# A change to a kernel

A Trainium2 kernel in raw Bass. Each change is traced through the code before it is run; then its result is given, and at the end why.

## The inputs

From the reference program:

~~~python
D_MODEL = 1024
BATCH = 1
SEQ = 1024
DEPTH = 2
DEC_BATCH = 8
DEC_SEQ = 1
PAST_LEN = 1024
PAGE_SIZE = 128
N_A_LAYERS = DEPTH // 2
N_B_LAYERS = DEPTH - N_A_LAYERS
MIX_W = 3 * D_MODEL // 4
MEM_W = D_MODEL - MIX_W
HEAD_DIM = 64
MEM_HEADS = MEM_W // HEAD_DIM
MEM_TOKENS = 256
MLSTM_HEADS = 4
MLSTM_DH = MIX_W // MLSTM_HEADS
MLSTM_CHUNK = 64
NSA_HEADS = MIX_W // HEAD_DIM
NSA_KV_HEADS = 2
NSA_GROUP = NSA_HEADS // NSA_KV_HEADS
CMP_LEN = 32
CMP_STRIDE = 16
CMP_HIDDEN = 128
SLC_BLOCK = 64
N_SELECT = 8
WINDOW = 512
WIN_QBLOCK = 128
SLC_QBLOCK = 64
REL_BUCKETS = 32
REL_MAX_EXACT = 16
REL_MAX_DIST = 128
D_FF = -(-(8 * D_MODEL) // (3 * 256)) * 256
A_COLS = 4 * MIX_W + 2 * MLSTM_HEADS + MEM_W
B_COLS = MIX_W + 3 * NSA_HEADS + MEM_W
KV_COLS = 3 * 2 * NSA_KV_HEADS * HEAD_DIM
EPS = 1e-6
NEG = -1e30
FORCED = 1e6
kernel_name = 'yoco_mlstm_nsa_decode_step'
~~~

The reference program's inputs, by name, type and shape:

~~~text
x_prompt: float32 [1, 1024, 1024]
x_sample: float32 [8, 1, 1024]
state_mlstm_c: float32 [1, 8, 4, 192, 192]
state_mlstm_n: float32 [1, 8, 4, 192]
state_mlstm_m: float32 [1, 8, 4]
cache_mem_kv: float32 [2, 8, 256, 2, 4, 64]
cache_cmp_kv: float32 [80, 128, 2, 2, 64]
cache_slc_kv: float32 [80, 128, 2, 2, 64]
cache_win_kv: float32 [8, 512, 2, 2, 64]
page_table: int32 [8, 8]
mem_prompt: float32 [1, 256, 1024]
g_mix: float32 [2, 1024]
w_in_a: float32 [1, 1024, 3336]
b_if: float32 [1, 8]
g_hnorm: float32 [1, 192]
w_in_b: float32 [1, 1024, 1060]
g_q: float32 [1, 64]
b_gate: float32 [1, 36]
rel_table: float32 [32, 12]
g_kv: float32 [1024]
w_kv: float32 [1024, 768]
g_k_slc: float32 [64]
g_k_win: float32 [64]
g_k_cmp: float32 [64]
cmp_pos: float32 [32, 2, 64]
cmp_w1: float32 [2, 32, 64, 128]
cmp_b1: float32 [2, 128]
cmp_w2: float32 [2, 128, 64]
cmp_b2: float32 [2, 64]
w_mem_kv: float32 [2, 1024, 512]
g_mem_k: float32 [2, 64]
g_mem_q: float32 [2, 64]
w_out: float32 [2, 1024, 1024]
g_ffn: float32 [2, 1024]
w_gu: float32 [2, 1024, 5632]
w_down: float32 [2, 2816, 1024]
~~~

## The kernel

This version passes the check below. Parts that the changes do not touch are left out, as marked.

~~~python
from contextlib import ExitStack
import concourse.bass as bass
from concourse import mybir
import numpy as np
F32 = mybir.dt.float32
F32R = mybir.dt.float32r
I32 = mybir.dt.int32
ALU = mybir.AluOpType
ACT = mybir.ActivationFunctionType
AX = mybir.AxisListType.X
P = 128
DM = 1024
SEQ = 1024
NB = 8
N = SEQ + NB
KC = DM // P
CH = N // 3
MIX = 768
HD = 64
MH = 4
DH = MIX // MH
MEM = 256
NH = 12
FF = 2816
FT = FF // P
FCUT = [0, 8, 15, 22]
EPS = 1e-6
NEG = -1e30
NT = SEQ // P
# ... lines 30 to 32 left out
    cols, at = [], 0
# ... lines 34 to 42 left out
    blk = np.zeros((P, P))
# ... lines 44 to 66 left out
def constants2():
    cols, at = [], 0
# ... lines 69 to 87 left out
    R = NB * NH
# ... lines 89 to 100 left out
    at = np.arange(len(d))
# ... lines 102 to 111 left out
def step(nc, A, O, stop=99):
    with ExitStack() as ctx:
        top = [(nc.sbuf_base + 63) // 64 * 64]
        def place(name, shape, dt=F32, at=None):
            size = 4 * int(np.prod(shape[1:]))
            where = top[0] if at is None else at
            if at is None:
                top[0] += (size + 63) // 64 * 64
            return nc.alloc_sbuf_tensor_at(name, list(shape), dt, offset=where)
        def sem(name):
            return ctx.enter_context(nc.semaphore(name))
# ... lines 123 to 127 left out
        w_hi_at = top[0]
# ... lines 129 to 139 left out
        mix = place("mix", [P, KC, N], at=arena)
        a2 = arena + 4 * KC * N
# ... lines 142 to 156 left out
        ps = ctx.enter_context(nc.psum_tensor("ps", [P, 8, 512], F32))
        def C(name, rows=P, lo=0, n=None):
            at, r, w = _C[name]
            return con[0:rows, at + lo:at + (w if n is None else lo + n)]
# ... lines 161 to 441 left out
        wk_at = w_hi_at - 8 * DM
# ... lines 443 to 476 left out
            def turned(i, T, slot):
                for half in range(2):
                    dve.wait_ge(v_tr, 2 * i + half + 1)
                    for p0, n, h, c0 in v_heads(i):
                        ins = dve.tensor_copy(
                            v_ext[:, 4 * half:4 * half + 4, h, c0:c0 + n],
                            ps[:, 6 + half, :].rearrange("p (s d) -> p s d", s=4)[:, :, p0:p0 + n])
                    ins.then_inc(v_cp, 1)
# ... lines 485 to 520 left out
        at = [wk_at + 8 * N]
# ... lines 522 to 595 left out
            dve.tensor_scalar(dg[:, :], C("ident", 4, 0, 4), R2[0:4, SEQ - 1:SEQ], None, ALU.mult)
# ... lines 597 to 612 left out
        for n_, (h_, c_, s_) in enumerate(units):
# ... lines 614 to 790 left out
        at[0] = wk_at
# ... lines 792 to 883 left out
        def samples_dve(dve):
# ... lines 885 to 920 left out
            X = MH * NB
# ... lines 922 to 996 left out
            def turn(i):
                pe.wait_ge(ma_n, base + i + 1)
                if i:
                    pe.wait_ge(ma_c, 2 * (base + i))
                if i < NT:
                    for h in range(MH):
                        for m in range(2):
                            mm = pe.transpose(ps[:, 4 + h // 2, ((h % 2) * 2 + m) * P:((h % 2) * 2 + m + 1) * P],
                                              ma_p[:, i % 2, h, m * P:(m + 1) * P], C("ident"))
                else:
                    for m in range(2):
                        mm = pe.transpose(ps[:, 4 + m, 0:32], ma_p[0:32, i % 2, 0, m * P:(m + 1) * P], C("ident", 32, 0, 32))
                mm.then_inc(ma_t, 1)
# ... lines 1010 to 1037 left out
        def attend_act(act, l):
            base = l * U
            def exps(i):
                act.wait_ge(ma_m, base + i + 1)
                if i >= 2:
                    act.wait_ge(ma_t, base + i - 1)
                rows, hs = (P, MH) if i < NT else (32, 1)
                for h in range(hs):
                    c = (h % 2) * 2 + h // 2
                    ins = act.activation(ma_p[0:rows, i % 2, h, :], ps[0:rows, 2 * (i % 2) + h % 2, (h // 2) * MEM:(h // 2 + 1) * MEM],
                                         ACT.Exp, bias=ma_f[0:rows, 1, i % 2, c:c + 1], scale=0.125,
                                         accum_out=ma_f[0:rows, 2, i % 2, c:c + 1])
                ins.then_inc(ma_e, 1)
            def turned(i):
                act.wait_ge(ma_t, base + i + 1)
                if i:
                    act.wait_ge(ma_pv, base + i)
                n = P if i < NT else 32
                t = 4 if i < NT else 1
                act.activation(ma_pt[:, 0:t, 0:n], ps[:, 4, 0:t * n].rearrange("p (m t) -> p m t", m=t),
                               ACT.Copy).then_inc(ma_c, 1)
            def outputs(i):
# ... lines 1060 to 1063 left out
                else:
                    for h in range(MH):
                        p0, j = 64 * (h % 2), h // 2
                        ins = act.activation(mix[p0:p0 + 64, 6 + j, SEQ:N],
# ... lines 1068 to 1080 left out
        def attend_dve(dve, l):
# ... lines 1082 to 1090 left out
            def maxes(i):
                dve.wait_ge(ma_s, base + i + 1)
                rows, hs = (P, MH) if i < NT else (32, 1)
                src = (ps[:, 2 * (i % 2):2 * (i % 2) + 2, :].rearrange("p a (h m) -> p (a h) m", h=2) if i < NT
                       else ps[0:32, 2 * (i % 2), 0:MEM].unsqueeze(1))
                dve.tensor_reduce(ma_f[0:rows, 0, i % 2, 0:hs], src, AX, ALU.max)
                dve.drain()
                dve.tensor_scalar(ma_f[0:rows, 1, i % 2, 0:hs], ma_f[0:rows, 0, i % 2, 0:hs], -0.125, None,
                                  ALU.mult).then_inc(ma_m, 1)
            def norm(i):
                rows, hs = (P, MH) if i < NT else (32, 1)
                dve.wait_ge(ma_e, base + i + 1)
                dve.reciprocal(ma_f[0:rows, 3, i % 2, 0:hs], ma_f[0:rows, 2, i % 2, 0:hs])
                dve.drain()
                for h in range(hs):
                    c = (h % 2) * 2 + h // 2
                    ins = dve.tensor_scalar(ma_p[0:rows, i % 2, h, :], ma_p[0:rows, i % 2, h, :],
                                            ma_f[0:rows, 3, i % 2, c:c + 1], None, ALU.mult)
                ins.then_inc(ma_n, 1)
            def turned(i):
                dve.wait_ge(ma_t, base + i + 1)
                if i:
                    dve.wait_ge(ma_pv, base + i)
                if i < NT:
                    dve.tensor_copy(ma_pt[:, 4:8, :], ps[:, 5, :].rearrange("p (m t) -> p m t", m=4)).then_inc(ma_c, 1)
                else:
                    dve.tensor_copy(ma_pt[:, 1, 0:32], ps[:, 5, 0:32]).then_inc(ma_c, 1)
# ... lines 1118 to 1135 left out
        def sum_x(act, name, norm, first=False, chain=True):
# ... lines 1137 to 1161 left out
        def ffn_dve(dve, l):
            for q in range(3):
# ... lines 1164 to 1166 left out
                def evac(i, T, slot, j, base=base, par=T0 % 2):
# ... lines 1168 to 1174 left out
                    dve.tensor_tensor(hid_lo[:, j, :], f_t[:, :], hid_hi[:, j, :].bitcast(F32),
                                      ALU.subtract).then_inc(hid_ready, 1)
# ... lines 1177 to 1186 left out
        h_end = h_at + 8 * KC * N
        def pack(at, name, shape, dt=F32):
            size = (4 * int(np.prod(shape[1:])) + 31) // 32 * 32
            t = place(name, shape, dt, at=at[0])
# ... lines 1191 to 1206 stand in the diff
        xp = pack(p_at, "xp", [P, 2, 2, 2, 512])
        pages = pack(p_at, "pages", [P, 2, 4, 512])
# ... lines 1209 to 1215 left out
        ckq = pack(k_at, "ckq", [64, 18, HD])
# ... lines 1217 to 1227 left out
        scratch = nc.dram_tensor("line_dram", (NH, 384), F32)
        kv_e = sem("kv_e")
        b_ld, b_pe, b_ac, b_dm, b_br = sem("b_ld"), sem("b_pe"), sem("b_ac"), sem("b_dm"), sem("b_br")
        kv_t, kv_c = sem("kv_t"), sem("kv_c")
# ... lines 1232 to 1235 left out
            seg_act(act, "kv", evac, chain=False)
        def bias_sp(sp):
# ... lines 1238 to 1252 stand in the diff
                mm = pe.matmul(ps[:, 1, u * NH:(u + 1) * NH], oh[:, u * P:(u + 1) * P], tab[:, :], start=True, stop=True)
            mm.then_inc(b_pe, 1)
# ... lines 1255 to 1258 left out
        def bias_act(act):
            act.wait_ge(b_pe, 1)
            act.activation(line[:, :], ps[0:NH, 0, 0:384], ACT.Copy).then_inc(b_ac, 1)
# ... lines 1262 to 1264 left out
            for q in range(3):
                act.activation(bias[:, 2 * q:2 * q + 2, :], ps[:, 2 + q, :].rearrange("p (h c) -> p h c", h=2), ACT.Copy)
        def bias_dve(dve):
            dve.memset(tab[32:33, :], NEG).then_inc(b_br, 1)
            dve.wait_ge(b_pe, 3)
            for q in range(3, 6):
                dve.tensor_copy(bias[:, 2 * q:2 * q + 2, :], ps[:, 2 + q, :].rearrange("p (h c) -> p h c", h=2))
        kn_sq = place("kn_sq", [P, 2, N], at=h_at + 12288)
        kn_rt = place("kn_rt", [P, 2, N], at=h_at + 12288 + 8 * N)
        def keys_act(act):
            tl = lambda t: mix[:, 2 + 2 * t, :]
# ... lines 1276 to 1285 stand in the diff
                for half in range(2):
                    n = 2 * br + half
                    act.wait_ge(kv_t, n + 1)
                    act.activation(vv[:, br, 4 * half:4 * half + 4, :],
                                   ps[:, 6 + half, :].rearrange("p (s d) -> p s d", s=4), ACT.Copy).then_inc(kv_c, 1)
# ... lines 1291 to 1293 left out
        def keys_pe(pe):
            hnorm_pe(pe, 2, CH, 3, kn_sq)
            for br in range(2):
                for half in range(2):
                    if br:
                        pe.wait_ge(kv_c, 2 * br + half - 1)
# ... lines 1300 to 1304 left out
        z_ld, z_pg = sem("z_ld"), [sem("z_pg0"), sem("z_pg1")]
        z_x, z_t, z_h, z_g, z_o, z_oc, z_pe0, z_hb = (sem(x) for x in ("z_x", "z_t", "z_h", "z_g", "z_o", "z_oc", "z_pe0", "z_hb"))
        z_u, z_th, z_n, z_n2, z_nt, z_nc = (sem(x) for x in ("z_u", "z_th", "z_n", "z_n2", "z_nt", "z_nc"))
        def cmp_sp(sp):
            sp.dma_start(w1[:, :, :, :], A["w1"]).then_inc(z_ld, 16)
            sp.dma_start(w2[:, :, :], A["w2"]).then_inc(z_ld, 16)
            sp.dma_start(posT[:, :, :], A["posT"]).then_inc(z_ld, 16)
# ... lines 1312 to 1321 left out
        def cmp_pe(pe):
# ... lines 1323 to 1327 left out
            def turn(s):
                pe.wait_ge(z_pg[(s - 1) % 2], 16 * 8 * ((s - 1) // 2 + 1))
                for c in range(2):
                    for g in range(2):
                        k = 4 * (s - 1) + 2 * c + g
                        if k >= 2:
                            pe.wait_ge(z_x, 4 + k - 1)
                        for q in range(4):
                            o = (2 * c + g) * P
                            mm = pe.transpose(ps[:, k % 2, q * P:(q + 1) * P], pages[:, (s - 1) % 2, q, o:o + P], C("ident"))
                        mm.then_inc(z_t, 1)
# ... lines 1339 to 1370 left out
        def cmp_act(act):
# ... lines 1372 to 1376 left out
            def copies(s):
                if s == 0:
                    for c in range(2):
                        for g in range(2):
                            for t in range(2):
                                ins = act.activation(xp[64 * t:64 * t + 64, 0, c, g, :],
# ... lines 1383 to 1392 left out
            def gelu(s):
                for c in range(2):
# ... lines 1395 to 1398 left out
                    act.activation(g_u[:, 0, :], ps[:, 2 + c, 0:126], ACT.Identity, bias=hb[:, c:c + 1]).then_inc(z_u, 1)
# ... lines 1400 to 1402 left out
                    act.activation(g_u[:, 3, :], g_u[:, 2, :], ACT.Tanh, scale=float(np.sqrt(2 / np.pi))).then_inc(z_hb, 1)
# ... lines 1404 to 1414 left out
            act.activation(ckr[0:63, 0, :], ckr[0:63, 1, :], ACT.Sqrt, bias=eps_c[0:63, 0:1], scale=1.0 / HD).then_inc(z_nc, 1)
            act.wait_ge(z_nt, 1)
# ... lines 1417 to 1424 stand in the diff
                s, c = n // 2, n % 2
                dve.wait_ge(z_hb, 2 * n + 1)
                dve.tensor_scalar(g_u[:, 1, :], g_u[:, 1, :], 0.044715, 1.0, ALU.mult, ALU.add)
# ... lines 1428 to 1430 left out
                dve.tensor_scalar(g_u[:, 3, :], g_u[:, 3, :], 1.0, 0.5, ALU.add, ALU.mult)
                dve.drain()
# ... lines 1433 to 1439 stand in the diff
            dve.wait_ge(z_nc, 1)
            dve.tensor_reduce(ckr[0:63, 1, :], ckq[0:63, :, :], AX, ALU.add)
            dve.drain()
            dve.sem_inc(z_n2, 1)
            dve.wait_ge(z_nc, 2)
            dve.reciprocal(ckr[0:63, 0, :], ckr[0:63, 0, :])
# ... lines 1446 to 1448 left out
            dve.tensor_tensor(ck4, ck4, rr.unsqueeze(3).to_broadcast([63, NS, 2, HD]), ALU.mult)
            dve.drain()
            flat = cko[0:63, :, 0, :].rearrange("p s (g d) -> p s g d", g=2)
            dve.tensor_tensor(flat, flat, gkr[0:63, :].unsqueeze(1).unsqueeze(1).to_broadcast([63, NS, 2, HD]),
# ... lines 1453 to 1474 stand in the diff
        UN = 2 * NT
        JOBS = 12 * UN
        job = lambda n: (n // 12, (n % 12) // 2, n % 2)
        def first_key(n):
            u, z, br = job(n)
            i = u % NT
# ... lines 1481 to 1501 stand in the diff
            act.activation(gt[0:NB, NT, :], ps[0:NB, 7, 0:36], ACT.Copy)
        def gates1_pe(pe):
# ... lines 1504 to 1509 stand in the diff
        def A_act(act, u):
# ... lines 1511 to 1546 stand in the diff
            dve.drain()
            dve.reciprocal(cf[:, 2, 0:6], cf[:, 1, 0:6])
            dve.drain()
            if i == 0:
# ... lines 1551 to 1613 stand in the diff
                g, i, _ = unit(u)
                if n >= 2:
                    pe.wait_ge(j_e, n - 1)
                pe.wait_ge(u_m, u + 1)
                r = 64 if br else 80
                k0 = first_key(n) * P
# ... lines 1620 to 1713 stand in the diff
                u, z, br = job(n)
                g, i, _ = unit(u)
                dve.wait_ge(j_s, n + 1)
                nk = nkt(n) * P
                s = ps[:, 2 * (n % 2):2 * (n % 2) + 2, :].rearrange("p a k -> p (a k)")
                w = min(256, nk)
                dve.tensor_tensor(s[:, nk - w:nk], s[:, nk - w:nk], bias[:, 6 * g + z, 256 - w:256], ALU.add)
# ... lines 1721 to 1765 stand in the diff
        vs_at = s_at[0]
# ... lines 1767 to 1783 left out
        assert s_at[0] <= h_end
        t_at = [a2]
        vs_w = pack(t_at, "vs_w", [P, NB, 4, P])
# ... lines 1787 to 1789 left out
        def k_of(b, pg):
            return (w_hi_at - vs_at) // 4 + (b % 2) * SEQ + pg * P
        def page_to(b, pg):
# ... lines 1793 to 1799 stand in the diff
        def snsa_sp(sp):
            sp.dma_start(pt2[:, :], A["pt"]).then_inc(y_ld, 16)
            sp.wait_ge(y_ld, 16)
            sp.dma_start(tabr[0:32, :].rearrange("p (b h) -> p b h", b=NB), A["table8"]).then_inc(y_ld, 16)
            sp.dma_start(ohs[:, :], A["ohs"]).then_inc(y_ld, 16)
            for b in range(NB):
                if b >= 2:
                    sp.wait_ge(y_s, b - 1)
                for pg in range(8):
                    v = sp.value_load(pt2[0:1, b * 8 + pg:b * 8 + pg + 1], min_val=0, max_val=A["slc"].shape[0] - 1)
                    sp.dma_start(page_to(b, pg), A["slc"][v]).then_inc(y_k[b % 2], 16)
                sp.dma_start(kTw[:, b % 2, :], A["win_k"][b]).then_inc(y_w[b % 2], 16)
                sp.dma_start(vs_w[:, b, :, :], A["win_v"][b]).then_inc(y_v, 16)
# ... lines 1813 to 1858 left out
        def snsa_act(act):
# ... lines 1860 to 1864 left out
            act.activation(sp_[:, 0:64], sp_[:, 0:64], ACT.Exp, bias=sfm[:, 0, 0:1],
                           accum_out=sfm[:, 1, 0:1]).then_inc(y_e, 1)
            for br in range(2):
                act.wait_ge(y_m, 2 + br)
                c0, n = (64, 1025) if br == 0 else (1090, 512)
                act.activation(sp_[:, c0:c0 + n], sp_[:, c0:c0 + n], ACT.Exp, bias=sfm[:, 0, 1 + br:2 + br],
                               accum_out=sfm[:, 1, 1 + br:2 + br]).then_inc(y_e, 1)
# ... lines 1872 to 1880 left out
        def snsa_dve(dve):
# ... lines 1882 to 1924 left out
            sj = ims[:, 2, :].unsqueeze(2).to_broadcast([R, 17, 17])
# ... lines 1926 to 1960 left out
                dve.tensor_scalar(dgn[:, br, :], C("ident", R, 0, R), sp_[:, c0:c0 + 1], None, ALU.mult)
# ... lines 1962 to 1966 left out
        def projb_act(act):
            def evac(i, T, slot, j):
                act.wait_ge(tile_done, T + 1)
                if isinstance(i, int) and i == 8:
                    act.activation(three(rows2[:, :]), ps[0:36, 3 * slot:3 * slot + 3, 0:CH], ACT.Sigmoid,
                                   bias=G("b_gate", 0, 36)).then_inc(tile_free, 1)
# ... lines 1973 to 1976 left out
        block = ctx.enter_context(nc.Block())
        @block.sync
        def _(sp):
# ... lines 1980 to 2015 left out
        def _(act):
# ... lines 2017 to 2051 left out
            fence(act, 14)
            gates1_act(act)
# ... lines 2054 to 2059 stand in the diff
            fence(act, 16)
            snsa_act(act)
# ... lines 2062 to 2065 left out
            fence(act, 19)
            sum_x(act, "out1", 4, first=True)
# ... lines 2068 to 2073 stand in the diff
            fence(dve, 1)
            dve.wait_ge(ld, 32)
# ... lines 2076 to 2107 left out
            fence(dve, 14)
            hnorm_dve(dve, lambda t: mix[:, t, :], lambda t: mix[:, t, :], 8, N,
# ... lines 2110 to 2115 stand in the diff
            fence(dve, 17)
            attend_dve(dve, 1)
# ... lines 2118 to 2120 left out
            add_x(dve, "out1", first=True, norm=4)
# ... lines 2122 to 2125 left out
        def _(pe):
# ... lines 2127 to 2177 left out
    cols, at = [], 0
# ... lines 2179 to 2209 left out
def lay(w, tiles, kk=KC):
# ... lines 2211 to 2215 left out
def lay_inputs(x):
# ... lines 2217 to 2229 left out
    for l in range(2):
# ... lines 2231 to 2233 left out
        for q in range(3):
            k0, k1 = FCUT[q], FCUT[q + 1]
# ... lines 2236 to 2240 left out
    cut = lambda a, h: (a[:, h, :P], a[:, h, P:]) if h % 2 == 0 else (a[:, h, 64:], a[:, h, :64])
# ... lines 2242 to 2250 left out
    mk = x["cache_mem_kv"]
# ... lines 2252 to 2283 left out
    pc = np.stack([state(r["o_cb"][:, h, :DH], r["o_cs"][:, h, :DH], h) for h in range(MH)])[None, None]
# ... lines 2285 to 2303 left out
    A = {k: nc.dram_tensor(k, v.shape, mybir.dt.from_np(v.dtype), kind="ExternalInput").ap() for k, v in arrays.items()}
# ... lines 2305 to 2308 left out
~~~

## The check

Each version is built for the chip and then run in the instruction-level simulator with its race detector on. The run must end, and the outputs must be finite and agree with the reference within bounds. A version can fail by a data race, a semaphore race, a deadlock, NaN or inf, wrong values, a read of memory that it has not written, or a refusal by the build. The simulator fills memory that was never written with NaN and refuses most reads of bytes that still belong to an earlier tile.

## Change 1, to the kernel above

~~~diff
--- before.py
+++ after.py
@@ -1191,16 +1191,16 @@
             at[0] += size
             return t
         k_at = [a2]
-        kk = pack(k_at, "kk", [80, 2, 2, SEQ])
+        kr = pack(k_at, "kr", [P, 2, SEQ])
         vv = pack(k_at, "vv", [P, 2, NT, P])
         bias = pack(k_at, "bias", [P, NH, 256])
         cbias = pack(k_at, "cbias", [P, NH, 16])
-        ckp = pack(k_at, "ckp", [64, 2, 64])
+        ckp = pack(k_at, "ckp", [P, 64])
         cvp = pack(k_at, "cvp", [64, P])
         ck_s = pack(k_at, "ck_s", [P, NB, 64])
         cv_s = pack(k_at, "cv_s", [64, NB, P])
         kvn = pack(k_at, "kvn", [P, 6, NB])
-        pass
+        blk = pack(k_at, "blk", [80, SEQ])
         assert k_at[0] <= arena_end
         p_at = [h_at]
         w1 = pack(p_at, "w1", [P, 2, 16, P])
@@ -1238,15 +1238,13 @@
             sp.dma_start(oh[:, :], A["oh"]).then_inc(b_ld, 16)
             sp.dma_start(tab[0:32, :], A["table"]).then_inc(b_ld, 16)
             sp.dma_start(anti[:, :], A["anti"]).then_inc(b_ld, 16)
-            for br in range(2):
-                for g in range(2):
-                    sp.dma_start(kk[64:80, br, g, :], A["blocks"]).then_inc(b_ld, 16)
+            sp.dma_start(blk[64:80, :], A["blocks"]).then_inc(b_ld, 16)
             sp.wait_ge(b_ac, 1)
             sp.dma_start(scratch.ap(), line[:, :]).then_inc(b_dm, 16)
             sp.wait_ge(b_dm, 16)
             sp.dma_start(braw[:, :, :], bass.AP(tensor=scratch, offset=0, ap=[[1, P], [384, NH], [1, 256]])).then_inc(b_dm, 16)
         def bias_pe(pe):
-            pe.wait_ge(b_ld, 16 * 7)
+            pe.wait_ge(b_ld, 16 * 4)
             pe.wait_ge(b_br, 1)
             pe.matmul(ps[0:NH, 0, 0:384], tab[:, :], oh[:, 16 * P:16 * P + 384], start=True, stop=True).then_inc(b_pe, 1)
             for u in range(16):
@@ -1276,10 +1274,7 @@
             hnorm_act(act, tl, 2, CH, 3, kn_sq, kn_rt)
             act.wait_ge(hn_o, hn_base["act"])
             act.activation(kvn[:, :, :], mix[:, 0:6, SEQ:N], ACT.Copy)
-            for br in range(2):
-                for g in range(2):
-                    ins = act.activation(kk[0:64, br, g, :], mix[64 * g:64 * g + 64, 2 + 2 * br, 0:SEQ], ACT.Copy)
-            ins.then_inc(kv_e, 1)
+            act.activation(kr[:, :, :], mix[:, 2:6:2, 0:SEQ], ACT.Copy).then_inc(kv_e, 1)
             act.dma_start(O["o_kv"], mix[:, 0:6, :]).then_inc(out_s, 16)
             outs[0] += 1
             for br in range(2):
@@ -1417,8 +1412,7 @@
             for s in range(1, NS):
                 act.activation(ck_s[:, s - 1, 0:63], ps[:, s // 5, (s % 5) * 64:(s % 5) * 64 + 63], ACT.Copy)
                 act.activation(cv_s[0:63, s - 1, :], cko[0:63, s, 1, :], ACT.Copy)
-            for g in range(2):
-                act.activation(ckp[:, g, 0:63], ps[64 * g:64 * g + 64, 0, 0:63], ACT.Copy)
+            act.activation(ckp[:, 0:63], ps[:, 0, 0:63], ACT.Copy)
             act.activation(cvp[0:63, :], cko[0:63, 0, 1, :], ACT.Copy)
         def cmp_dve(dve):
             for n in range(2 * NS):
@@ -1433,7 +1427,7 @@
                 if n >= 4:
                     dve.wait_ge(z_o, n - 3)
                 dve.tensor_tensor(hid[:, c, s % 2, :], g_u[:, 3, :], g_u[:, 0, :], ALU.mult).then_inc(z_g, 1)
-            dve.memset(ckp[:, :, :], 0.0)
+            dve.memset(ckp[:, :], 0.0)
             dve.memset(cvp[:, :], 0.0)
             dve.memset(cv_s[:, :, :], 0.0)
             dve.memset(ck_s[:, :, :], 0.0)
@@ -1453,22 +1447,26 @@
                               ALU.mult).then_inc(z_n, 1)
         q_at = [h_at]
         c2 = pack(q_at, "c2", [P, A["con2"].shape[1]])
-        qs = pack(q_at, "qs", [80, 2, 6, P])
+        qA = pack(q_at, "qA", [P, 2, 6, P], F32R)
+        qB = pack(q_at, "qB", [80, 2, 6, P], F32R)
         pc = pack(q_at, "pc", [P, 6, 64])
         pcg = pack(q_at, "pcg", [P, 6, 64])
         pct = pack(q_at, "pct", [64, 2, 6, P])
         cf = pack(q_at, "cf", [P, 4, 8])
         sz = pack(q_at, "sz", [P, 72])
-        im = pack(q_at, "im", [P, 3, 16])
-        rk = pack(q_at, "rk", [P, 2, 256])
+        im = pack(q_at, "im", [P, 4, 16])
         mk = pack(q_at, "mk", [P, 16])
+        top8 = pack(q_at, "top8", [P, 8])
         gt = pack(q_at, "gt", [P, 9, 36])
+        ckA = pack(q_at, "ckA", [P, 2, 64], F32R)
+        jf = pack(q_at, "jf", [P, 3, 4])
         gt_end = q_at[0]
-        pj = pack(q_at, "pj", [P, 2, SEQ])
-        pt = pack(q_at, "pt", [P, 2, 8, P])
-        jf = pack(q_at, "jf", [P, 2, 4])
+        pj = pack(q_at, "pj", [P, 3, SEQ])
+        kkB = pack(q_at, "kkB", [80, 2, 2, SEQ], F32R)
+        assert q_at[0] <= h_end
+        pt = place("pt", [P, 2, 8, P], at=wk_at)
+        kkA = place("kkA", [P, 2, 2, SEQ], F32R, at=w_hi_at)
         g_raw = rows2
-        assert q_at[0] <= h_end
         def K2(name, rows=P, lo=0, n=None):
             at, r, w = _C2[name]
             return c2[0:rows, at + lo:at + (w if n is None else lo + n)]
@@ -1481,21 +1479,30 @@
             return max(0, i - 4) if br else 0
         def nkt(n):
             return job(n)[0] % NT + 1 - first_key(n)
-        D_AT, A_AT, C_AT = 9, 3, 5
-        uses4, uses5 = {}, {}
-        def _count():
-            a = b = 0
-            for ev in [("D", 0)] + [e for n in range(JOBS) for e in ((
-                    [("D", n // 12 + 1)] if n % 12 == D_AT and n // 12 + 1 < UN else []) + [("J", n)])]:
-                uses4[ev], uses5[ev] = a, b
-                a += 1
-                b += 1 if ev[0] == "D" or nkt(ev[1]) > 4 else 0
-        _count()
-        (j_s, j_m, j_e, j_n, j_t, j_4, j_5, j_v, j_o) = (sem(x) for x in (
-            "j_s", "j_m", "j_e", "j_n", "j_t", "j_4", "j_5", "j_v", "j_o"))
-        (u_q, u_s, u_x, u_e, u_k, u_mt, u_m, u_t) = (sem(x) for x in (
-            "u_q", "u_s", "u_x", "u_e", "u_k", "u_mt", "u_m", "u_t"))
-        ga_s, ga_t, ga_c, c2_ld = sem("ga_s"), sem("ga_t"), sem("ga_c"), sem("c2_ld")
+        A_AT, D_AT = 2, 9
+        def _ring():
+            slot, count, hist = {}, [0, 0], []
+            def turn(key, parts):
+                for part in range(parts):
+                    count[part] += 1
+                    slot[key + (part,)] = (4 + len(hist) % 2, hist[-2] if len(hist) > 1 else None, (part, count[part]))
+                    hist.append((part, count[part]))
+            turn(("D", 0), 2)
+            for n in range(JOBS + 1):
+                if n % 12 == D_AT and n // 12 + 1 < UN:
+                    turn(("D", n // 12 + 1), 2)
+                if n:
+                    turn(("J", n - 1), 2 if nkt(n - 1) > 4 else 1)
+            return slot
+        ring = _ring()
+        long_jobs = [0]
+        for n_ in range(JOBS):
+            long_jobs.append(long_jobs[-1] + (nkt(n_) > 4))
+        (j_s, j_m, j_e, j_r, j_n, j_ta, j_tb, j_4, j_5, j_v, j_o) = (sem(x) for x in (
+            "j_s", "j_m", "j_e", "j_r", "j_n", "j_ta", "j_tb", "j_4", "j_5", "j_v", "j_o"))
+        (u_h, u_q, u_s, u_x, u_e, u_p, u_g, u_k, u_mt, u_m, u_ta, u_tb) = (sem(x) for x in (
+            "u_h", "u_q", "u_s", "u_x", "u_e", "u_p", "u_g", "u_k", "u_mt", "u_m", "u_ta", "u_tb"))
+        ga_t, c2_ld, k_hi, k_lo = sem("ga_t"), sem("c2_ld"), sem("k_hi"), sem("k_lo")
         def gates1_act(act):
             act.wait_ge(ga_t, 1)
             act.activation(gt[:, 0:NT, :], ps[:, 6, 0:36 * NT].rearrange("p (s c) -> p s c", c=36), ACT.Copy)
@@ -1504,6 +1511,29 @@
             for s in range(NT):
                 pe.transpose(ps[:, 6, s * 36:(s + 1) * 36], g_raw[:, s * P:(s + 1) * P], C("ident", 36, 0, 36))
             pe.transpose(ps[0:NB, 7, 0:36], g_raw[:, SEQ:N], C("ident", 36, 0, 36)).then_inc(ga_t, 1)
+        def split_k_act(act):
+            act.activation(ckA[0:64, 0, :], ckp[0:64, :], ACT.Copy)
+            act.activation(ckA[0:64, 1, :], ckp[64:P, :], ACT.Copy)
+            act.activation(ckA[64:P, 1, :], ckp[64:P, :], ACT.Copy).then_inc(k_hi, 1)
+            for g in range(2):
+                act.activation(kkA[0:64, :, g, :], kr[64 * g:64 * g + 64, :, :], ACT.Copy)
+                if g:
+                    act.activation(kkA[64:P, :, 1, :], kr[64:P, :, :], ACT.Copy)
+                act.drain()
+                act.sem_inc(k_hi, 1)
+                act.activation(kkB[0:64, :, g, :], kr[64 * g:64 * g + 64, :, :], ACT.Copy)
+                act.activation(kkB[64:80, 0, g, :], blk[64:80, :], ACT.Copy).then_inc(k_hi, 1)
+        def split_k_dve(dve):
+            dve.wait_ge(k_hi, 1)
+            for g in range(2):
+                rows = slice(64 * g, 64 * g + 64)
+                ins = dve.tensor_tensor(ckA[64:P, g, :], ckp[rows, :], ckA[rows, g, :].bitcast(F32), ALU.subtract)
+            ins.then_inc(k_lo, 1)
+            for g in range(2):
+                rows = slice(64 * g, 64 * g + 64)
+                dve.wait_ge(k_hi, 2 * g + 2)
+                dve.tensor_tensor(kkA[64:P, :, g, :], kr[rows, :, :], kkA[rows, :, g, :].bitcast(F32),
+                                  ALU.subtract).then_inc(k_lo, 1)
         def unit(u):
             g, i = u // NT, u % NT
             return g, i, 8 * (i + 1)
@@ -1511,36 +1541,49 @@
             g, i, w = unit(u)
             if u >= 2:
                 act.wait_ge(j_s, 12 * (u - 1))
+            for half in (0, 64):
+                for r in range(2):
+                    ins = act.activation(qA[half:half + 64, u % 2, r::2, :],
+                                         mix[64 * r:64 * r + 64, 3 * g:3 * g + 3, i * P:(i + 1) * P], ACT.Copy, scale=0.125)
+            ins.then_inc(u_h, 1)
+        def Q_dve(dve, u):
+            g, i, w = unit(u)
+            dve.wait_ge(u_h, u + 1)
             for r in range(2):
-                ins = act.activation(qs[0:64, u % 2, r::2, :], mix[64 * r:64 * r + 64, 3 * g:3 * g + 3, i * P:(i + 1) * P],
-                                     ACT.Copy, scale=0.125)
+                rows = slice(64 * r, 64 * r + 64)
+                ins = dve.scalar_tensor_tensor(out=qB[0:64, u % 2, r::2, :], in0=mix[rows, 3 * g:3 * g + 3, i * P:(i + 1) * P],
+                                               scalar=0.125, in1=qA[rows, u % 2, r::2, :].bitcast(F32),
+                                               op0=ALU.mult, op1=ALU.subtract)
             ins.then_inc(u_q, 1)
         def A_pe(pe, u):
             g, i, w = unit(u)
             pe.wait_ge(u_q, u + 1)
             if u >= 1:
                 pe.wait_ge(u_m, u)
+            else:
+                pe.wait_ge(k_lo, 1)
             for z in range(6):
-                mm = pe.matmul(ps[:, 7, z * 64:z * 64 + w], qs[0:64, u % 2, z, :], ckp[:, g, 0:w], start=True, stop=True)
+                pe.matmul(ps[:, 7, z * 64:z * 64 + w], qA[:, u % 2, z, :], ckA[:, g, 0:w], start=True, stop=False)
+                mm = pe.matmul(ps[:, 7, z * 64:z * 64 + w], qB[0:64, u % 2, z, :], ckA[0:64, g, 0:w], start=False, stop=True)
             mm.then_inc(u_s, 1)
         def A_dve(dve, u):
             g, i, w = unit(u)
             dve.wait_ge(u_s, u + 1)
             s = ps[:, 7, 0:384].rearrange("p (z n) -> p z n", z=6)
             n0 = max(0, w - 16)
-            if n0:
-                dve.tensor_copy(pc[:, :, 0:n0], s[:, :, 0:n0])
-            dve.tensor_tensor(pc[:, :, n0:w], s[:, :, n0:w], cbias[:, 6 * g:6 * g + 6, 16 - (w - n0):16], ALU.add)
-            dve.drain()
-            dve.tensor_reduce(cf[:, 0, 0:6], pc[:, :, 0:w], AX, ALU.max)
-            dve.drain()
-            dve.tensor_tensor(pc[:, :, 0:w], pc[:, :, 0:w], cf[:, 0, 0:6].unsqueeze(2).to_broadcast([P, 6, w]),
+            dve.tensor_tensor(s[:, :, n0:w], s[:, :, n0:w], cbias[:, 6 * g:6 * g + 6, 16 - (w - n0):16], ALU.add)
+            dve.drain()
+            dve.tensor_reduce(cf[:, 0, 0:6], s[:, :, 0:w], AX, ALU.max)
+            dve.drain()
+            if u:
+                dve.wait_ge(u_g, u)
+            dve.tensor_tensor(pc[:, :, 0:w], s[:, :, 0:w], cf[:, 0, 0:6].unsqueeze(2).to_broadcast([P, 6, w]),
                               ALU.subtract).then_inc(u_x, 1)
         def C_act(act, u):
             g, i, w = unit(u)
             act.wait_ge(u_x, u + 1)
             act.activation(pc[:, :, 0:w], pc[:, :, 0:w], ACT.Exp).then_inc(u_e, 1)
-        def C_dve(dve, u):
+        def C1_dve(dve, u):
             g, i, w = unit(u)
             dve.wait_ge(u_e, u + 1)
             dve.tensor_reduce(cf[:, 1, 0:6], pc[:, :, 0:w], AX, ALU.add)
@@ -1551,63 +1594,72 @@
                 dve.tensor_scalar(cf[:, 2, 0:6], cf[:, 2, 0:6], K2("seen")[:, 0:1], None, ALU.mult)
                 dve.drain()
             dve.tensor_tensor(pc[:, :, 0:w], pc[:, :, 0:w], cf[:, 2, 0:6].unsqueeze(2).to_broadcast([P, 6, w]), ALU.mult)
+            dve.memset(sz[:, :], 0.0)
+        def C2_dve(dve, u):
+            g, i, w = unit(u)
             dve.drain()
             dve.scalar_tensor_tensor(out=pc[:, :, 0:w], in0=pc[:, :, 0:w], scalar=TINY, in1=pc[:, :, 0:w],
-                                     op0=ALU.is_ge, op1=ALU.mult)
-            dve.memset(sz[:, :], 0.0)
-            dve.drain()
+                                     op0=ALU.is_ge, op1=ALU.mult).then_inc(u_p, 1)
+            dve.drain()
+            dve.tensor_reduce(sz[:, 4:4 + w], pc[:, :, 0:w].rearrange("p z n -> p n z"), AX, ALU.add)
+        def C3_dve(dve, u):
+            dve.drain()
+            dve.tensor_reduce(im[:, 0, :], sz[:, 4:68].rearrange("p (j r) -> p j r", r=4)[:, :, 0:3], AX, ALU.add)
+            dve.drain()
+            dve.scalar_tensor_tensor(out=im[:, 1, :], in0=im[:, 0, :], scalar=2.0, in1=sz[:, 7:71:4], op0=ALU.mult, op1=ALU.add)
+            dve.drain()
+            dve.tensor_tensor(im[:, 0, :], im[:, 1, :], sz[:, 3:67:4], ALU.add)
+        def C4_dve(dve, u):
+            g, i, w = unit(u)
+            dve.drain()
+            dve.tensor_tensor(im[:, 1, :], im[:, 0, :], K2("valid", P, 16 * i, 16), ALU.mult)
+            dve.drain()
+            dve.tensor_tensor(im[:, 2, :], im[:, 1, :], K2("forced", P, 16 * i, 16), ALU.add)
+        def C5_dve(dve, u):
+            dve.drain()
+            dve.max(out=top8[:, :], in_=im[:, 2, :])
+            dve.drain()
+            dve.match_replace(out=im[:, 3, :], in_to_replace=top8[:, :], in_values=im[:, 2, :], imm_value=-4.0)
+            dve.drain()
+            dve.tensor_scalar(mk[:, :], im[:, 3, :], -2.0, NEG, ALU.is_gt, ALU.mult).then_inc(u_k, 1)
+        def C_pool(pool, u):
+            g, i, w = unit(u)
+            pool.wait_ge(u_p, u + 1)
             if u >= 1:
-                dve.wait_ge(u_t, u)
-            dve.tensor_tensor(pcg[:, :, 0:w], pc[:, :, 0:w],
-                              gt[:, i, 6 * g:6 * g + 6].unsqueeze(2).to_broadcast([P, 6, w]), ALU.mult)
-            dve.tensor_reduce(sz[:, 4:4 + w], pc[:, :, 0:w].rearrange("p z n -> p n z"), AX, ALU.add)
-            dve.drain()
-            dve.tensor_reduce(im[:, 0, :], sz[:, 4:68].rearrange("p (j r) -> p j r", r=4)[:, :, 0:3], AX, ALU.add)
-            dve.drain()
-            dve.scalar_tensor_tensor(out=im[:, 1, :], in0=im[:, 0, :], scalar=2.0, in1=sz[:, 7:71:4], op0=ALU.mult, op1=ALU.add)
-            dve.drain()
-            dve.tensor_tensor(im[:, 0, :], im[:, 1, :], sz[:, 3:67:4], ALU.add)
-            dve.drain()
-            dve.tensor_tensor(im[:, 1, :], im[:, 0, :], K2("valid", P, 16 * i, 16), ALU.mult)
-            dve.drain()
-            dve.tensor_tensor(im[:, 2, :], im[:, 1, :], K2("forced", P, 16 * i, 16), ALU.add)
-            dve.drain()
-            sj = im[:, 2, :].unsqueeze(2).to_broadcast([P, 16, 16])
-            si = im[:, 2, :].unsqueeze(1).to_broadcast([P, 16, 16])
-            r0 = rk[:, 0, :].rearrange("p (j i) -> p j i", j=16)
-            r1 = rk[:, 1, :].rearrange("p (j i) -> p j i", j=16)
-            dve.tensor_tensor(r0, si, sj, ALU.is_equal)
-            dve.tensor_tensor(r1, si, sj, ALU.is_gt)
-            dve.drain()
-            dve.tensor_tensor(rk[:, 0, :], rk[:, 0, :], K2("before"), ALU.mult)
-            dve.drain()
-            dve.tensor_tensor(rk[:, 1, :], rk[:, 1, :], rk[:, 0, :], ALU.add)
-            dve.drain()
-            dve.tensor_reduce(im[:, 0, :], r1, AX, ALU.add)
-            dve.drain()
-            dve.tensor_scalar(mk[:, :], im[:, 0, :], 7.5, NEG, ALU.is_gt, ALU.mult).then_inc(u_k, 1)
+                pool.wait_ge(u_tb, u)
+            pool.tensor_tensor(pcg[:, :, 0:w], pc[:, :, 0:w],
+                               gt[:, i, 6 * g:6 * g + 6].unsqueeze(2).to_broadcast([P, 6, w]), ALU.mult).then_inc(u_g, 1)
+        def ring_wait(pe, key):
+            bank, before, _ = ring[key]
+            if before:
+                pe.wait_ge((j_4, j_5)[before[0]], before[1])
+            return bank
         def D_pe(pe, u):
             g, i, w = unit(u)
             pe.wait_ge(u_k, u + 1)
             pe.transpose(ps[0:16, 7, 384:512], mk[:, :], C("ident")).then_inc(u_mt, 1)
-            if uses4[("D", u)]:
-                pe.wait_ge(j_4, uses4[("D", u)])
-            if uses5[("D", u)]:
-                pe.wait_ge(j_5, uses5[("D", u)])
-            for z in range(6):
-                mm = pe.transpose(ps[0:w, 4 + z // 4, (z % 4) * P:(z % 4 + 1) * P], pcg[:, z, 0:w], C("ident"))
-            mm.then_inc(u_t, 1)
+            pe.wait_ge(u_g, u + 1)
+            bank = ring_wait(pe, ("D", u, 0))
+            for z in range(4):
+                mm = pe.transpose(ps[0:w, bank, z * P:(z + 1) * P], pcg[:, z, 0:w], C("ident"))
+            mm.then_inc(u_ta, 1)
+            bank = ring_wait(pe, ("D", u, 1))
+            for z in range(2):
+                mm = pe.transpose(ps[0:w, bank, z * P:(z + 1) * P], pcg[:, 4 + z, 0:w], C("ident"))
+            mm.then_inc(u_tb, 1)
         def D_act(act, u):
             g, i, w = unit(u)
             act.wait_ge(u_mt, u + 1)
-            act.activation(qs[64:80, u % 2, :, :], ps[0:16, 7, 384:512].unsqueeze(1).to_broadcast([16, 6, P]),
+            act.activation(qB[64:80, u % 2, :, :], ps[0:16, 7, 384:512].unsqueeze(1).to_broadcast([16, 6, P]),
                            ACT.Copy).then_inc(u_m, 1)
-            act.wait_ge(u_t, u + 1)
-            act.activation(pct[0:w, u % 2, 0:4, :], ps[0:w, 4, :].rearrange("p (z t) -> p z t", z=4), ACT.Copy).then_inc(j_4, 1)
+            act.wait_ge(u_ta, u + 1)
+            act.activation(pct[0:w, u % 2, 0:4, :], ps[0:w, ring[("D", u, 0)][0], :].rearrange("p (z t) -> p z t", z=4),
+                           ACT.Copy).then_inc(j_4, 1)
         def D_dve(dve, u):
             g, i, w = unit(u)
-            dve.wait_ge(u_t, u + 1)
-            dve.tensor_copy(pct[0:w, u % 2, 4:6, :], ps[0:w, 5, 0:256].rearrange("p (z t) -> p z t", z=2)).then_inc(j_5, 1)
+            dve.wait_ge(u_tb, u + 1)
+            dve.tensor_copy(pct[0:w, u % 2, 4:6, :],
+                            ps[0:w, ring[("D", u, 1)][0], 0:256].rearrange("p (z t) -> p z t", z=2)).then_inc(j_5, 1)
         def nsa_pe(pe):
             def scores(n):
                 u, z, br = job(n)
@@ -1620,94 +1672,101 @@
                 nk = nkt(n) * P
                 for c in range(0, nk, 512):
                     w = min(512, nk - c)
-                    mm = pe.matmul(ps[:, 2 * (n % 2) + c // 512, 0:w], qs[0:r, u % 2, z, :],
-                                   kk[0:r, br, g, k0 + c:k0 + c + w], start=True, stop=True)
+                    o = ps[:, 2 * (n % 2) + c // 512, 0:w]
+                    pe.matmul(o, qA[:, u % 2, z, :], kkA[:, br, g, k0 + c:k0 + c + w], start=True, stop=False)
+                    mm = pe.matmul(o, qB[0:r, u % 2, z, :], kkB[0:r, br, g, k0 + c:k0 + c + w], start=False, stop=True)
                 mm.then_inc(j_s, 1)
             def turn(n):
                 pe.wait_ge(j_n, n + 1)
-                pe.wait_ge(j_4, uses4[("J", n)])
-                if nkt(n) > 4:
-                    pe.wait_ge(j_5, uses5[("J", n)])
-                for t in range(nkt(n)):
-                    mm = pe.transpose(ps[:, 4 + t // 4, (t % 4) * P:(t % 4 + 1) * P], pj[:, n % 2, t * P:(t + 1) * P], C("ident"))
-                mm.then_inc(j_t, 1)
+                for part in range(2 if nkt(n) > 4 else 1):
+                    bank = ring_wait(pe, ("J", n, part))
+                    for t in range(4 * part, min(4 * part + 4, nkt(n))):
+                        mm = pe.transpose(ps[:, bank, (t % 4) * P:(t % 4 + 1) * P], pj[:, n % 3, t * P:(t + 1) * P], C("ident"))
+                    mm.then_inc((j_ta, j_tb)[part], 1)
             def values(n):
                 u, z, br = job(n)
                 g, i, w = unit(u)
                 p0 = 64 * (z % 2)
                 o = ps[p0:p0 + 64, 6, (z // 2) * P:(z // 2 + 1) * P]
-                if n % 12 == 0 and u:
-                    pe.wait_ge(j_o, u)
                 if n % 12 == 0:
-                    pe.wait_ge(j_4, uses4[("D", u)] + 1)
-                    pe.wait_ge(j_5, uses5[("D", u)] + 1)
+                    if u:
+                        pe.wait_ge(j_o, u)
+                    pe.wait_ge(j_4, ring[("D", u, 0)][2][1])
+                    pe.wait_ge(j_5, ring[("D", u, 1)][2][1])
                 if not br:
                     pe.matmul(o, cvp[0:w, g * HD:(g + 1) * HD], pct[0:w, u % 2, z, :], start=True, stop=False,
                               skip_group_check=True)
-                pe.wait_ge(j_4, uses4[("J", n)] + 1)
-                if nkt(n) > 4:
-                    pe.wait_ge(j_5, uses5[("J", n)] + 1)
+                pe.wait_ge(j_4, ring[("J", n, 0)][2][1])
                 for t in range(nkt(n)):
+                    if t == 4:
+                        pe.wait_ge(j_5, ring[("J", n, 1)][2][1])
                     mm = pe.matmul(o, vv[:, br, first_key(n) + t, g * HD:(g + 1) * HD], pt[:, n % 2, t, :],
                                    start=False, stop=(br == 1 and t == nkt(n) - 1), skip_group_check=True)
                 mm.then_inc(j_v, 1)
             A_pe(pe, 0)
             D_pe(pe, 0)
+            pe.wait_ge(k_hi, 3)
+            pe.wait_ge(k_lo, 2)
             scores(0)
             scores(1)
-            for n in range(JOBS):
+            for n in range(JOBS + 2):
                 u = n // 12 + 1
                 if n + 2 < JOBS:
+                    if n + 2 == 12 * NT:
+                        pe.wait_ge(k_hi, 5)
+                        pe.wait_ge(k_lo, 3)
                     scores(n + 2)
                 if u < UN and n % 12 == D_AT:
                     D_pe(pe, u)
-                turn(n)
-                if n:
-                    values(n - 1)
+                if 1 <= n <= JOBS:
+                    turn(n - 1)
+                if n >= 2:
+                    values(n - 2)
                 if u < UN and n % 12 == A_AT:
                     A_pe(pe, u)
-            values(JOBS - 1)
         def nsa_act(act):
             def exps(n):
                 act.wait_ge(j_m, n + 1)
-                if n >= 2:
-                    act.wait_ge(j_t, n - 1)
+                if n >= 3:
+                    if nkt(n - 3) > 4:
+                        act.wait_ge(j_tb, long_jobs[n - 2])
+                    else:
+                        act.wait_ge(j_ta, n - 2)
                 nk = nkt(n) * P
                 src = ps[:, 2 * (n % 2):2 * (n % 2) + 2, :].rearrange("p a k -> p (a k)")[:, 0:nk]
-                act.activation(pj[:, n % 2, 0:nk], src, ACT.Exp, bias=jf[:, n % 2, 0:1],
-                               accum_out=jf[:, n % 2, 1:2]).then_inc(j_e, 1)
-            A_act(act, 0)
-            C_act(act, 0)
-            D_act(act, 0)
+                act.activation(pj[:, n % 3, 0:nk], src, ACT.Exp, bias=jf[:, n % 3, 0:1],
+                               accum_out=jf[:, n % 3, 1:2]).then_inc(j_e, 1)
             def turned(n):
-                act.wait_ge(j_t, n + 1)
+                act.wait_ge(j_ta, n + 1)
                 if n >= 2:
                     act.wait_ge(j_v, n - 1)
                 m = min(4, nkt(n))
-                act.activation(pt[:, n % 2, 0:m, :], ps[:, 4, 0:m * P].rearrange("p (m t) -> p m t", m=m),
+                act.activation(pt[:, n % 2, 0:m, :],
+                               ps[:, ring[("J", n, 0)][0], 0:m * P].rearrange("p (m t) -> p m t", m=m),
                                ACT.Copy).then_inc(j_4, 1)
             def heads(u):
                 g, i, _ = unit(u)
                 act.wait_ge(j_v, 12 * (u + 1))
                 act.activation(mix[:, 3 * g:3 * g + 3, i * P:(i + 1) * P],
                                ps[:, 6, 0:384].rearrange("p (j t) -> p j t", j=3), ACT.Copy).then_inc(j_o, 1)
+            C_act(act, 0)
+            D_act(act, 0)
             exps(0)
-            for n in range(JOBS):
+            for n in range(JOBS + 1):
                 u = n // 12 + 1
+                if n + 1 < JOBS:
+                    exps(n + 1)
+                if u < UN and n % 12 == D_AT:
+                    D_act(act, u)
                 if n:
                     turned(n - 1)
                 if n % 12 == 1 and n > 12:
                     heads(u - 2)
-                if u < UN and n % 12 == D_AT:
-                    D_act(act, u)
-                if n + 1 < JOBS:
-                    exps(n + 1)
                 if u < UN:
                     if n % 12 == A_AT - 1:
                         A_act(act, u)
-                    if n % 12 == C_AT:
+                    if n % 12 == A_AT + 1:
                         C_act(act, u)
-            turned(JOBS - 1)
             heads(UN - 1)
         def nsa_dve(dve):
             def maxes(n):
@@ -1721,45 +1780,67 @@
                 if br and i >= 4:
                     dve.tensor_tensor(s[:, 0:P], s[:, 0:P], K2("edge"), ALU.add)
                 dve.drain()
-                dve.tensor_reduce(jf[:, n % 2, 0:1], s[:, 0:nk], AX, ALU.max, negate=True).then_inc(j_m, 1)
-            def norm(n):
-                u, z, br = job(n)
-                g, i, _ = unit(u)
-                nk = nkt(n) * P
+                dve.tensor_reduce(jf[:, n % 3, 0:1], s[:, 0:nk], AX, ALU.max, negate=True).then_inc(j_m, 1)
+            def recip(n):
                 dve.wait_ge(j_e, n + 1)
-                dve.reciprocal(jf[:, n % 2, 2:3], jf[:, n % 2, 1:2])
-                dve.drain()
-                dve.tensor_scalar(pj[:, n % 2, 0:nk], pj[:, n % 2, 0:nk], jf[:, n % 2, 2:3],
-                                  gt[:, i, 12 * (1 + br) + 6 * g + z:12 * (1 + br) + 6 * g + z + 1],
-                                  ALU.mult, ALU.mult).then_inc(j_n, 1)
-            A_dve(dve, 0)
-            C_dve(dve, 0)
-            D_dve(dve, 0)
+                dve.reciprocal(jf[:, n % 3, 2:3], jf[:, n % 3, 1:2]).then_inc(j_r, 1)
             def turned(n):
                 if nkt(n) > 4:
-                    dve.wait_ge(j_t, n + 1)
+                    dve.wait_ge(j_tb, long_jobs[n + 1])
                     if n >= 2:
                         dve.wait_ge(j_v, n - 1)
                     m = nkt(n) - 4
                     dve.tensor_copy(pt[:, n % 2, 4:4 + m, :],
-                                    ps[:, 5, 0:m * P].rearrange("p (m t) -> p m t", m=m)).then_inc(j_5, 1)
+                                    ps[:, ring[("J", n, 1)][0], 0:m * P].rearrange("p (m t) -> p m t", m=m)).then_inc(j_5, 1)
+            def select(u):
+                A_dve(dve, u)
+                yield
+                C1_dve(dve, u)
+                yield
+                C2_dve(dve, u)
+                yield
+                C3_dve(dve, u)
+                yield
+                C4_dve(dve, u)
+                yield
+                C5_dve(dve, u)
+            Q_dve(dve, 0)
+            for _ in select(0):
+                pass
+            D_dve(dve, 0)
             maxes(0)
             maxes(1)
-            for n in range(JOBS):
+            steps = iter(())
+            for n in range(JOBS + 1):
                 u = n // 12 + 1
-                norm(n)
+                if n < JOBS:
+                    recip(n)
+                if n + 2 < JOBS:
+                    maxes(n + 2)
+                if u < UN and n % 12 == D_AT:
+                    D_dve(dve, u)
                 if n:
                     turned(n - 1)
-                if u < UN and n % 12 == D_AT:
-                    D_dve(dve, u)
-                if n + 2 < JOBS:
-                    maxes(n + 2)
                 if u < UN:
+                    if n % 12 == A_AT - 1:
+                        Q_dve(dve, u)
                     if n % 12 == A_AT:
-                        A_dve(dve, u)
-                    if n % 12 == C_AT:
-                        C_dve(dve, u)
-            turned(JOBS - 1)
+                        steps = select(u)
+                    next(steps, None)
+            for _ in steps:
+                pass
+        def nsa_pool(pool):
+            C_pool(pool, 0)
+            for n in range(JOBS):
+                u, z, br = job(n)
+                g, i, _ = unit(u)
+                nk = nkt(n) * P
+                pool.wait_ge(j_r, n + 1)
+                pool.tensor_scalar(pj[:, n % 3, 0:nk], pj[:, n % 3, 0:nk], jf[:, n % 3, 2:3],
+                                   gt[:, i, 12 * (1 + br) + 6 * g + z:12 * (1 + br) + 6 * g + z + 1],
+                                   ALU.mult, ALU.mult).then_inc(j_n, 1)
+                if u + 1 < UN and n % 12 == A_AT + 3:
+                    C_pool(pool, u + 1)
         R = NB * NH
         s_at = [h_at + ((4 * A["con2"].shape[1] + 31) // 32 * 32)]
         gt2 = pack(s_at, "gt2", [NB, 36])
@@ -1793,7 +1874,7 @@
             to_v, to_k = v_of(b, pg), k_of(b, pg)
             return both[:, to_v:to_v + 2 * (to_k - to_v)].rearrange("p (a s) -> p a s", a=2)[:, :, 0:P]
         kTw = pack(t_at, "kTw", [P, 2, 512])
-        assert t_at[0] <= a2 + 4 * (4 * SEQ + 2 * NT * P + NH * 256)
+        assert t_at[0] <= a2 + 4 * (2 * SEQ + 2 * NT * P + NH * 256)
         y_ld, y_k, y_v, y_w = sem("y_ld"), [sem("y_k0"), sem("y_k1")], sem("y_v"), [sem("y_w0"), sem("y_w1")]
         y_q, y_s, y_c, y_ce, y_g, y_gs, y_m, y_e, y_p, y_n, y_nc, y_x = (sem(x) for x in (
             "y_q", "y_s", "y_c", "y_ce", "y_g", "y_gs", "y_m", "y_e", "y_p", "y_n", "y_nc", "y_x"))
@@ -2054,6 +2135,7 @@
             hnorm_act(act, lambda t: mix[:, t, :], 8, CH, 3, hb_sq, hb_rt)
             fence(act, 15)
             act.wait_ge(c2_ld, 16)
+            split_k_act(act)
             nsa_act(act)
             act.drain()
             act.activation(gt2[:, :], gt[0:NB, NT, :], ACT.Copy)
@@ -2068,6 +2150,9 @@
             norm_act(act, 4)
             ffn_act(act, 1)
             fence(act, 20)
+        @block.gpsimd
+        def _(pool):
+            nsa_pool(pool)
         @block.vector
         def _(dve):
             mem_dve(dve)
@@ -2110,6 +2195,7 @@
                       lambda t: G("g_q") if t < 6 else G("g_mem_q", 1), hb_rt)
             fence(dve, 15)
             dve.wait_ge(c2_ld, 16)
+            split_k_dve(dve)
             nsa_dve(dve)
             fence(dve, 16)
             snsa_dve(dve)
~~~

### Trace

1. The hunks, in order.
 - Placement: `kk` becomes `kr` [P,2,SEQ], `ckp` becomes [P,64], and `blk` [80,SEQ] is added.
 - bias_sp/bias_pe: one DMA into `blk[64:80]` replaces four; the wait falls from 16·7 to 16·4.
 - keys_act: one copy into `kr` carries `kv_e`.
 - cmp_act and cmp_dve: a single `ckp` copy and a 2-D memset.
 - NSA tiles: `qA`, `qB`, `ckA`, `kkA`, `kkB` (F32R), `top8`, three-slot `pj` and `jf`, and `pt`/`kkA` at `wk_at`/`w_hi_at`.
 - Semaphores: `uses4`/`uses5` give way to `ring`; new are `j_r`, `j_ta`, `j_tb`, `u_h`, `u_p`, `u_g`, `u_ta`, `u_tb`, `k_hi`, `k_lo`.
 - split_k_act and split_k_dve make high and low parts of the keys.
 - A_act now increments `u_h`; the new Q_dve waits on it and increments `u_q`; A_pe issues two matmuls per head.
 - Selection is cut into C1 to C5, with C_pool on GpSimd.
 - D_pe, D_act, D_dve, turn and values use the bank ring, banks 4 and 5.
 - nsa_act and nsa_dve are reordered; nsa_pool and a gpsimd block are added.
 - The `kTw` assert uses 2·SEQ; split calls go in after fence 15.

2. Does the `b_ld` count fit? DMAs printed before the wait are `oh`, `tab`, `anti` and `blk`: four at 16 each, 64 in all. The old code had three plus four, which is 112 = 16·7. The new 16·4 matches.

3. Does the space fit? In q_at after `c2`: qA, qB and pct are 6144 each (18432), pc and pcg 3072, cf 128, sz 288, im 256, mk 64, top8 32, gt 1312 after rounding, ckA 512, jf 64, pj 12288, kkB 16384. The sum is 52832. h_end − h_at is 8·8·1032 = 66048, so `c2` may take 13216 bytes, 3304 columns per partition. Its width is in left-out lines; the named printed pieces (valid and forced at 128, before at 256, edge at 128, seen at 1) total far less. In k_at the change is −8192 for keys, −256 for ckp and +4096 for blk, so it shrinks. `pt` takes 2·8·128·4 = 8192 bytes at `wk_at = w_hi_at - 8 * DM`, ending exactly where `kkA` begins. The `kTw` limit is 28672, against 16384 + 4096 printed; lines 1787 to 1789 are left out, so that total cannot be formed.

4. Are the new operands legal? The subtractions in split_k_dve take `ckp[rows]` with `ckA[rows]`, and `kr[rows]` with `kkA[rows]`: both inputs start at the same partition, 0 or 64. Q_dve does likewise with `mix[rows]` and `qA[rows]`. The Trainium skill's VectorE page warns about two SBUF inputs starting in different quadrants, and none do here. C_pool and the Pool `tensor_scalar` name only SBUF tiles (pc, gt, pcg, pj, jf); GpSimd cannot access PSUM, and none is asked for. In A_dve each instruction has one PSUM input beside an SBUF one.

5. Do the split handshakes finish? `k_hi` goes to 1 after ckA, 2 after the g=0 high part, 3 after kkB g=0, then 4 and 5. split_k_dve waits for 1, 2 and 4, and raises `k_lo` to 1, 2 and 3. For g=1 the DVE rewrites `kkA[64:P,:,1]` in place, after `act.drain()` and `act.sem_inc(k_hi, 1)`. For g=0 rows 64 to 127 receive only the low part. None of these waits depends on the later phase, so both engines go on into nsa_act and nsa_dve.

6. What starts unit 0? Old nsa_act ran `A_act(act, 0)`, `C_act(act, 0)`, `D_act(act, 0)`. All three lines are removed. The added ones, after heads, are `C_act(act, 0)` and `D_act(act, 0)`, then `exps(0)`. Question: is A_act for unit 0 called anywhere else? The remaining call is in the loop: `if n % 12 == A_AT - 1: A_act(act, u)` with `u = n // 12 + 1`. A_AT is 2, so the first call is at n = 1 with u = 1; the last is at n = 169 with u = 15. u = 0 is never given. split_k_act, printed whole, has no such call, and the block prints `split_k_act(act)` followed directly by `nsa_act(act)`.

7. Does something else raise `u_h`? It is a new name, and its only increment is A_act's `ins.then_inc(u_h, 1)`. Left-out lines are unchanged ones and cannot name it. Q_dve opens with `dve.wait_ge(u_h, u + 1)`; for u = 0 it needs 1.

8. Following the queues from there:
 - ACT: `C_act(act, 0)` waits `u_x >= 1`.
 - DVE: `Q_dve(dve, 0)` waits `u_h >= 1` with the semaphore at 0; `select(0)`, whose A_dve would raise `u_x`, stands behind it.
 - PE: `A_pe(pe, 0)` waits `u_q >= 1`, which only Q_dve raises.
 - Pool: `C_pool(pool, 0)` waits `u_p >= 1`, raised in C2_dve.
 The A_act that could raise `u_h` stands behind C_act(0), D_act(0), exps(0) and exps(1) on ACT's own stream. So ACT waits for DVE and DVE for ACT. No schedule breaks that ring.

9. The remaining places, briefly. The ring starts with ("D",0,0) in bank 4 and ("D",0,1) in bank 5, no wait; ("J",0,0) takes bank 4 and waits j_4 ≥ 1. For n = 0, nkt is 1, so only one part turns. The reuse of a `pj` slot waits for job n−3's transpose through `j_ta` or `long_jobs`. At the far end n = JOBS + 1 does values(JOBS − 1), after turn(JOBS − 1) at n = JOBS. These counts agree, though the run never reaches them.

10. Weighing. The layout, the counts and the split handshake show no earlier certain fault; a refusal over `c2` or `kTw` rests on unseen widths and is unlikely. The missing unit 0 query load is certain on every schedule, after fence 15 and before any NSA score. The forecast is a deadlock, with DVE on `u_h`, ACT on `u_x`, PE on `u_q` and Pool on `u_p`.

Verdict before the run: it deadlocks (chance of passing: 2 in 100).

### Result

The version deadlocked.

~~~text
DeadlockException: Deadlock detected!
simulate(): machine quiescent with 27 timeline(s) still parked — deadlock:
  core 0 I-1574: parked on SemWait { wait: SyncWait { sync_type: semaphore, id: 108, ant_name: Some("fence"), wait_mode: sem_ge_imm, wait_value: Some(48), wait_reg: None }, receive_overhead_ns: 0 }
  core 0 I-18711: parked on SemWait { wait: SyncWait { sync_type: semaphore, id: 218, ant_name: Some("u_q"), wait_mode: sem_ge_imm, wait_value: Some(1), wait_reg: None }, receive_overhead_ns: 12 }
  core 0 I-4421: parked on SemWait { wait: SyncWait { sync_type: semaphore, id: 220, ant_name: Some("u_x"), wait_mode: sem_ge_imm, wait_value: Some(1), wait_reg: None }, receive_overhead_ns: 8 }
[cut]
~~~

## Trying a fix

Steps 6 to 8 found this fault. I-18711's `u_q` at 1 is `A_pe(pe, 0)`; I-4421's `u_x` at 1 is `C_act(act, 0)`. The `fence` wait for 48 is likely a later phase's. The message is cut before `u_h`. A repair must restore unit 0's `A_act` call.

~~~diff
--- before.py
+++ after.py
@@ -1750,4 +1750,5 @@
                 act.activation(mix[:, 3 * g:3 * g + 3, i * P:(i + 1) * P],
                                ps[:, 6, 0:384].rearrange("p (j t) -> p j t", j=3), ACT.Copy).then_inc(j_o, 1)
+            A_act(act, 0)
             C_act(act, 0)
             D_act(act, 0)
~~~

`A_act(act, 0)` raises `u_h` to 1 with no wait of its own, so `Q_dve`, `A_pe`, `select(0)` and then `C_act` can proceed. Later units find `u_h` at `u + 1`, as they expect. The remaining risk is what the deadlock hid: the F32R rounding, the tiles placed at `wk_at` and `w_hi_at`, and the unfenced Pool stream. The printed waits of the ring and the three slots agree, so a pass is likely. Chance of passing: 87 in 100.

The patched version passed the check.

The run confirms that `A_act(act, 0)` cures the deadlock and that no further fault shows in this check; the patched version was not run on a chip. The patch adds no wait and gives up no part of the change.

## Why change 1 failed

The rule comes from the code: each wait precedes, on its own stream, the increment that the other stream needs. Before the change, `A_act(act, 0)` stood ahead of `C_act(act, 0)` and started unit 0. A chip would hang as well: the Trainium skill's page on debugging hangs lists unsatisfiable semaphore waits as a cause.

The trace in hindsight. The forecast was right, by the real cause. Step 6 decided it; steps 7 and 8 turned it into the ring.

Step 4 is false in "In A_dve each instruction has one PSUM input beside an SBUF one": `dve.tensor_reduce(cf[:, 0, 0:6], s[:, :, 0:w], AX, ALU.max)` reads only PSUM. This does not touch the verdict.

The byte sum 52832, the `k_hi` and `k_lo` counts, and n = 169 recount correctly.

Step 3's `c2` width and full `kTw` total rested on left-out lines; the run got past the build, which settles both. The pass of the patched version bears out the split handshake of step 5 and the counts of step 9, which the first run never reached in full.

To carry over. When a change moves an engine's start-up calls and a loop covers only later units, list for unit 0 every semaphore that is waited on, find the call that raises it, and check that this call does not itself stand behind a wait that depends on it.
